# Placement and load schedule of the last two experts' down-projection weights in the MoE weight ring

A Trainium2 kernel in raw Bass, reviewed for correctness before it was run.

## The reference

~~~python
import math
import jax, jax.numpy as jnp
from jax import lax
import numpy as np
D_MODEL = 1024
BATCH = 1
SEQ = 1024
DEPTH = 1
DEC_BATCH = 8
DEC_SEQ = 1
PAST_LEN = 8192
PAGE_SIZE = 128
LRU_W = D_MODEL
LRU_HEADS = 16
LRU_BLOCK = LRU_W // LRU_HEADS
LRU_C = 8.0
CONV_W = 4
SSD_INNER = D_MODEL
SSD_HEADS = 16
SSD_HEAD_DIM = SSD_INNER // SSD_HEADS
SSD_GROUPS = 2
SSD_STATE = 128
SSD_CHUNK = 128
SSD_CONV_DIM = SSD_INNER + 2 * SSD_GROUPS * SSD_STATE
MIX_W = LRU_W + SSD_INNER
IN_COLS = 2 * LRU_W + SSD_INNER + SSD_CONV_DIM + SSD_HEADS
SPLITS = (LRU_W, 2 * LRU_W, 2 * LRU_W + SSD_INNER, 2 * LRU_W + SSD_INNER + SSD_CONV_DIM)
N_EXPERT_GROUPS = 4
EXPERTS_PER_GROUP = 8
N_EXPERTS = N_EXPERT_GROUPS * EXPERTS_PER_GROUP
TOP_K = 2
D_FF_EXPERT = D_MODEL // 2
MOE_BLOCK = 128
N_MOD = 6
LN_EPS = 1e-5
RMS_EPS = 1e-6
kernel_name = 'hymba_rglru_ssd_hmoe_step'
def layer_norm(x, g=None, b=None):
    xf = x.astype(jnp.float32)
    xc = xf - xf.mean(-1, keepdims=True)
    y = xc * lax.rsqrt((xc * xc).mean(-1, keepdims=True) + LN_EPS)
    if g is not None:
        y = y * g.astype(jnp.float32) + b.astype(jnp.float32)
    return y.astype(x.dtype)
def rms_norm(x, g):
    xf = x.astype(jnp.float32)
    y = xf * lax.rsqrt((xf * xf).mean(-1, keepdims=True) + RMS_EPS) * g.astype(jnp.float32)
    return y.astype(x.dtype)
def causal_conv(x, buf, w, b):
    L = x.shape[1]
    xp = jnp.concatenate([buf.astype(x.dtype), x], axis=1)
    y = xp[:, 0:L] * w[0]
    for k in range(1, CONV_W):
        y = y + xp[:, k:k + L] * w[k]
    return y + b, xp[:, -(CONV_W - 1):]
def rglru(x, h0, wa, ba, wx, bx, lam):
    b, L, W = x.shape
    xf = x.astype(jnp.float32)
    xb = xf.reshape(b, L, LRU_HEADS, LRU_BLOCK)
    r = jax.nn.sigmoid(jnp.einsum('blhi,hij->blhj', xb, wa.astype(jnp.float32)) + ba).reshape(b, L, W)
    i = jax.nn.sigmoid(jnp.einsum('blhi,hij->blhj', xb, wx.astype(jnp.float32)) + bx).reshape(b, L, W)
    log_a = -LRU_C * r * jax.nn.softplus(-lam.astype(jnp.float32))
    a = jnp.exp(log_a)
    u = jnp.sqrt(-jnp.expm1(2.0 * log_a)) * (i * xf)
    u = u.at[:, 0].add(a[:, 0] * h0.astype(jnp.float32))
    def combine(left, right):
        a_l, u_l = left
        a_r, u_r = right
        return a_l * a_r, a_r * u_l + u_r
    _, h = lax.associative_scan(combine, (a, u), axis=1)
    return h, h[:, -1]
def ssd_chunked(x, dt, A, bm, cm, s0):
    b, L, H, P = x.shape
    G, N = bm.shape[2], bm.shape[3]
    HG = H // G
    Q = SSD_CHUNK if L >= SSD_CHUNK else L
    nc = -(-L // Q)
    pad = nc * Q - L
    if pad:
        def padl(t):
            return jnp.pad(t, [(0, 0), (0, pad)] + [(0, 0)] * (t.ndim - 2))
        x, dt, bm, cm = padl(x), padl(dt), padl(bm), padl(cm)
    xc = x.reshape(b, nc, Q, G, HG, P)
    dtc = dt.reshape(b, nc, Q, G, HG)
    bc = bm.reshape(b, nc, Q, G, N)
    cc = cm.reshape(b, nc, Q, G, N)
    acs = jnp.cumsum(dtc * A.reshape(G, HG), axis=2)
    xdt = xc * dtc[..., None]
    causal = jnp.tril(jnp.ones((Q, Q), bool))[None, None, :, :, None, None]
    seg = acs[:, :, :, None] - acs[:, :, None, :]
    decay = jnp.where(causal, jnp.exp(jnp.where(causal, seg, 0.0)), 0.0)
    cb = jnp.einsum('bclgn,bcsgn->bclsg', cc, bc)
    y_diag = jnp.einsum('bclsgj,bcsgjp->bclgjp', cb[..., None] * decay, xdt)
    decay_end = jnp.exp(acs[:, :, -1:] - acs)
    chunk_states = jnp.einsum('bclgn,bclgj,bclgjp->bcgjpn', bc, decay_end, xdt)
    chunk_decay = jnp.exp(acs[:, :, -1])
    def step(s, inp):
        cd, cs = inp
        return cd[..., None, None] * s + cs, s
    s_fin, s_in = lax.scan(step, s0.reshape(b, G, HG, P, N),
                           (jnp.moveaxis(chunk_decay, 1, 0), jnp.moveaxis(chunk_states, 1, 0)))
    s_in = jnp.moveaxis(s_in, 0, 1)
    y_off = jnp.einsum('bclgn,bcgjpn,bclgj->bclgjp', cc, s_in, jnp.exp(acs))
    y = (y_diag + y_off).reshape(b, nc * Q, H, P)[:, :L]
    return y, s_fin.reshape(b, H, P, N)
def mixer(u, lru_conv0, lru_h0, ssd_conv0, ssd_s0, w_in, lru_conv_w, lru_conv_b, lru_wa, lru_ba,
          lru_wx, lru_bx, lru_lambda, lru_norm_g, ssd_conv_w, ssd_conv_b, ssd_dt_bias, ssd_a_log,
          ssd_d, ssd_norm_g, w_out):
    b, L, _ = u.shape
    proj = u @ w_in
    x_l, g_l, z, xbc, dt_raw = jnp.split(proj, SPLITS, axis=-1)
    x_lc, lru_conv_new = causal_conv(x_l, lru_conv0, lru_conv_w, lru_conv_b)
    h, h_last = rglru(x_lc, lru_h0, lru_wa, lru_ba, lru_wx, lru_bx, lru_lambda)
    y_l = rms_norm(h.astype(u.dtype) * jax.nn.gelu(g_l), lru_norm_g)
    xbc_c, ssd_conv_new = causal_conv(xbc, ssd_conv0, ssd_conv_w, ssd_conv_b)
    xbc_c = jax.nn.silu(xbc_c).astype(jnp.float32)
    gn = SSD_GROUPS * SSD_STATE
    xh = xbc_c[..., :SSD_INNER].reshape(b, L, SSD_HEADS, SSD_HEAD_DIM)
    bm = xbc_c[..., SSD_INNER:SSD_INNER + gn].reshape(b, L, SSD_GROUPS, SSD_STATE)
    cm = xbc_c[..., SSD_INNER + gn:].reshape(b, L, SSD_GROUPS, SSD_STATE)
    dt = jax.nn.softplus(dt_raw.astype(jnp.float32) + ssd_dt_bias.astype(jnp.float32))
    a = -jnp.exp(ssd_a_log.astype(jnp.float32))
    y, s_last = ssd_chunked(xh, dt, a, bm, cm, ssd_s0.astype(jnp.float32))
    y = (y + ssd_d.astype(jnp.float32)[:, None] * xh).reshape(b, L, SSD_INNER).astype(u.dtype)
    y_s = rms_norm(y * jax.nn.silu(z), ssd_norm_g)
    out = jnp.concatenate([y_l, y_s], axis=-1) @ w_out
    return out, (lru_conv_new, h_last.astype(u.dtype), ssd_conv_new, s_last.astype(u.dtype))
def hmoe(v, w_rg, b_rg, w_re, b_re, w_gate, w_up, w_down):
    T, D = v.shape
    vf = v.astype(jnp.float32)
    lg = vf @ w_rg.astype(jnp.float32) + b_rg.astype(jnp.float32)
    pg = jax.nn.softmax(lg, axis=-1)
    g_sel = jnp.argmax(lg, axis=-1)
    le = (vf @ w_re.astype(jnp.float32) + b_re.astype(jnp.float32)).reshape(T, N_EXPERT_GROUPS, EXPERTS_PER_GROUP)
    le_sel = jnp.take_along_axis(le, jnp.broadcast_to(g_sel[:, None, None], (T, 1, EXPERTS_PER_GROUP)), axis=1)[:, 0]
    top_v, top_i = lax.top_k(le_sel, TOP_K)
    gate = jnp.take_along_axis(pg, g_sel[:, None], axis=1) * jax.nn.softmax(top_v, axis=-1)
    eid = (g_sel[:, None] * EXPERTS_PER_GROUP + top_i).reshape(-1).astype(jnp.int32)
    tok = jnp.repeat(jnp.arange(T, dtype=jnp.int32), TOP_K)
    gw = gate.reshape(-1)
    order = jnp.argsort(eid)
    eid_s, tok_s, gw_s = eid[order], tok[order], gw[order]
    A = T * TOP_K
    counts = jnp.zeros((N_EXPERTS,), jnp.int32).at[eid].add(1)
    padded = ((counts + MOE_BLOCK - 1) // MOE_BLOCK) * MOE_BLOCK
    off = jnp.cumsum(counts) - counts
    pend = jnp.cumsum(padded)
    poff = pend - padded
    dest = poff[eid_s] + (jnp.arange(A, dtype=jnp.int32) - off[eid_s])
    NB = (A + N_EXPERTS * (MOE_BLOCK - 1) + MOE_BLOCK - 1) // MOE_BLOCK
    P = NB * MOE_BLOCK
    xpad = jnp.zeros((P, D), v.dtype).at[dest].set(v[tok_s])
    blk_e = jnp.clip(jnp.searchsorted(pend, jnp.arange(NB, dtype=jnp.int32) * MOE_BLOCK, side='right'), 0, N_EXPERTS - 1)
    def expert_block(args):
        xb, e = args
        hb = jax.nn.silu(xb @ w_gate[e]) * (xb @ w_up[e])
        return hb @ w_down[e]
    ypad = lax.map(expert_block, (xpad.reshape(NB, MOE_BLOCK, D), blk_e)).reshape(P, D)
    ys = (ypad[dest] * gw_s[:, None]).astype(v.dtype)
    return jnp.zeros((T, D), v.dtype).at[tok_s].add(ys)
def ada_mod(c, w, b):
    m = jax.nn.silu(c) @ w + b
    return m.reshape(c.shape[0], N_MOD, 1, D_MODEL)
def modulate(x, shift, scale):
    return layer_norm(x) * (1.0 + scale) + shift
def setup_inputs(seed: int = 0) -> dict:
    key = jax.random.key(seed)
    ks = iter(jax.random.split(key, 64))
    f32 = jnp.float32
    def nrm(shape, scale):
        return jax.random.normal(next(ks), shape, f32) * scale
    def unif(shape, lo, hi):
        return jax.random.uniform(next(ks), shape, f32, lo, hi)
    beta = (8.0 * DEPTH) ** -0.25
    Dp = DEPTH
    lru_a = unif((Dp, LRU_W), 0.9, 0.999) ** (1.0 / LRU_C)
    lru_lambda = jnp.log(lru_a) - jnp.log1p(-lru_a)
    dt0 = jnp.exp(unif((Dp, SSD_HEADS), math.log(1e-3), math.log(1e-1)))
    dt_bias = dt0 + jnp.log(-jnp.expm1(-dt0))
    return {
        'x_prompt': nrm((BATCH, SEQ, D_MODEL), 1.0),
        'x_sample': nrm((DEC_BATCH, DEC_SEQ, D_MODEL), 1.0),
        'c_prompt': nrm((BATCH, D_MODEL), 1.0),
        'c_sample': nrm((DEC_BATCH, D_MODEL), 1.0),
        'state_lru_conv': nrm((Dp, DEC_BATCH, CONV_W - 1, LRU_W), 1.0),
        'state_lru_h': nrm((Dp, DEC_BATCH, LRU_W), 0.5),
        'state_ssd_conv': nrm((Dp, DEC_BATCH, CONV_W - 1, SSD_CONV_DIM), 1.0),
        'state_ssd': nrm((Dp, DEC_BATCH, SSD_HEADS, SSD_HEAD_DIM, SSD_STATE), 0.5),
        'w_ada': nrm((Dp, D_MODEL, N_MOD * D_MODEL), D_MODEL ** -0.5),
        'b_ada': nrm((Dp, N_MOD * D_MODEL), 0.01),
        'w_in': nrm((Dp, D_MODEL, IN_COLS), D_MODEL ** -0.5),
        'lru_conv_w': nrm((Dp, CONV_W, LRU_W), 0.5),
        'lru_conv_b': nrm((Dp, LRU_W), 0.01),
        'lru_wa': nrm((Dp, LRU_HEADS, LRU_BLOCK, LRU_BLOCK), LRU_BLOCK ** -0.5),
        'lru_ba': nrm((Dp, LRU_HEADS, LRU_BLOCK), 0.01),
        'lru_wx': nrm((Dp, LRU_HEADS, LRU_BLOCK, LRU_BLOCK), LRU_BLOCK ** -0.5),
        'lru_bx': nrm((Dp, LRU_HEADS, LRU_BLOCK), 0.01),
        'lru_lambda': lru_lambda,
        'lru_norm_g': 1.0 + nrm((Dp, LRU_W), 0.02),
        'ssd_conv_w': nrm((Dp, CONV_W, SSD_CONV_DIM), 0.5),
        'ssd_conv_b': nrm((Dp, SSD_CONV_DIM), 0.01),
        'ssd_dt_bias': dt_bias,
        'ssd_a_log': jnp.log(unif((Dp, SSD_HEADS), 1.0, 16.0)),
        'ssd_d': 1.0 + nrm((Dp, SSD_HEADS), 0.1),
        'ssd_norm_g': 1.0 + nrm((Dp, SSD_INNER), 0.02),
        'w_out': nrm((Dp, MIX_W, D_MODEL), MIX_W ** -0.5 * beta),
        'ln1_g': 1.0 + nrm((Dp, D_MODEL), 0.02),
        'ln1_b': nrm((Dp, D_MODEL), 0.01),
        'w_rg': nrm((Dp, D_MODEL, N_EXPERT_GROUPS), D_MODEL ** -0.5),
        'b_rg': nrm((Dp, N_EXPERT_GROUPS), 0.01),
        'w_re': nrm((Dp, D_MODEL, N_EXPERTS), D_MODEL ** -0.5),
        'b_re': nrm((Dp, N_EXPERTS), 0.01),
        'w_gate': nrm((Dp, N_EXPERTS, D_MODEL, D_FF_EXPERT), D_MODEL ** -0.5),
        'w_up': nrm((Dp, N_EXPERTS, D_MODEL, D_FF_EXPERT), D_MODEL ** -0.5),
        'w_down': nrm((Dp, N_EXPERTS, D_FF_EXPERT, D_MODEL), D_FF_EXPERT ** -0.5 * beta),
        'ln2_g': 1.0 + nrm((Dp, D_MODEL), 0.02),
        'ln2_b': nrm((Dp, D_MODEL), 0.01),
    }
def reference(x_prompt, x_sample, c_prompt, c_sample, state_lru_conv, state_lru_h, state_ssd_conv,
              state_ssd, w_ada, b_ada, w_in, lru_conv_w, lru_conv_b, lru_wa, lru_ba, lru_wx, lru_bx,
              lru_lambda, lru_norm_g, ssd_conv_w, ssd_conv_b, ssd_dt_bias, ssd_a_log, ssd_d,
              ssd_norm_g, w_out, ln1_g, ln1_b, w_rg, b_rg, w_re, b_re, w_gate, w_up, w_down,
              ln2_g, ln2_b):
    alpha = (2.0 * DEPTH) ** 0.25
    xp, xs = x_prompt, x_sample
    bp = xp.shape[0]
    dtype = xp.dtype
    p_lc, p_lh, p_sc, p_ss = [], [], [], []
    s_lc, s_lh, s_sc, s_ss = [], [], [], []
    for l in range(DEPTH):
        mp = ada_mod(c_prompt, w_ada[l], b_ada[l])
        ms = ada_mod(c_sample, w_ada[l], b_ada[l])
        mix_w = (w_in[l], lru_conv_w[l], lru_conv_b[l], lru_wa[l], lru_ba[l], lru_wx[l], lru_bx[l],
                 lru_lambda[l], lru_norm_g[l], ssd_conv_w[l], ssd_conv_b[l], ssd_dt_bias[l],
                 ssd_a_log[l], ssd_d[l], ssd_norm_g[l], w_out[l])
        op, stp = mixer(modulate(xp, mp[:, 0], mp[:, 1]),
                        jnp.zeros((bp, CONV_W - 1, LRU_W), dtype),
                        jnp.zeros((bp, LRU_W), dtype),
                        jnp.zeros((bp, CONV_W - 1, SSD_CONV_DIM), dtype),
                        jnp.zeros((bp, SSD_HEADS, SSD_HEAD_DIM, SSD_STATE), dtype),
                        *mix_w)
        os_, sts = mixer(modulate(xs, ms[:, 0], ms[:, 1]),
                         state_lru_conv[l], state_lru_h[l], state_ssd_conv[l], state_ssd[l], *mix_w)
        xp = layer_norm(alpha * xp + mp[:, 2] * op, ln1_g[l], ln1_b[l])
        xs = layer_norm(alpha * xs + ms[:, 2] * os_, ln1_g[l], ln1_b[l])
        vp = modulate(xp, mp[:, 3], mp[:, 4])
        vs = modulate(xs, ms[:, 3], ms[:, 4])
        n_p = vp.shape[0] * vp.shape[1]
        f = hmoe(jnp.concatenate([vp.reshape(-1, D_MODEL), vs.reshape(-1, D_MODEL)], axis=0),
                 w_rg[l], b_rg[l], w_re[l], b_re[l], w_gate[l], w_up[l], w_down[l])
        xp = layer_norm(alpha * xp + mp[:, 5] * f[:n_p].reshape(xp.shape), ln2_g[l], ln2_b[l])
        xs = layer_norm(alpha * xs + ms[:, 5] * f[n_p:].reshape(xs.shape), ln2_g[l], ln2_b[l])
        p_lc.append(stp[0]); p_lh.append(stp[1]); p_sc.append(stp[2]); p_ss.append(stp[3])
        s_lc.append(sts[0]); s_lh.append(sts[1]); s_sc.append(sts[2]); s_ss.append(sts[3])
    return (xp, xs,
            jnp.stack(p_lc), jnp.stack(p_lh), jnp.stack(p_sc), jnp.stack(p_ss),
            jnp.stack(s_lc), jnp.stack(s_lh), jnp.stack(s_sc), jnp.stack(s_ss))
_drawn_inputs = setup_inputs
def setup_inputs(seed=0):
    import zlib
    import numpy as np
    out = dict(_drawn_inputs(seed))
    spreads = {}
    factors = {'b_ada': 3.345,
     'lru_conv_b': 3.138,
     'lru_ba': 29.557,
     'lru_bx': 8.0,
     'lru_norm_g': 58.725,
     'ssd_conv_b': 4.03,
     'ssd_d': 8.0,
     'ssd_norm_g': 27.191,
     'ln1_b': 4.948,
     'b_rg': 22.488,
     'b_re': 22.391,
     'ln2_g': 23.036,
     'ln2_b': 44.234}
    for name, (base, spread) in spreads.items():
        noise = np.random.default_rng([zlib.crc32(name.encode()), seed]).standard_normal(out[name].shape)
        drawn = base * np.exp(spread * noise) if base else spread * noise
        out[name] = __import__('jax').numpy.asarray(drawn.astype(out[name].dtype))
    for name, factor in factors.items():
        out[name] = (out[name] * factor).astype(out[name].dtype)
    return out
~~~

## The kernel before

This version passed the check below.

Parts that the change does not touch are left out, as marked.

~~~python
from contextlib import ExitStack
import numpy as np
import concourse.bass as bass
from concourse import mybir
F32 = mybir.dt.float32
F32R = mybir.dt.float32r
I32 = mybir.dt.int32
U32 = mybir.dt.uint32
ALU = mybir.AluOpType
ACT = mybir.ActivationFunctionType
AX = mybir.AxisListType
P = 128
D = 1024
KT = D // P
SEQ = 1024
NT = SEQ // P
DEC = 8
CONV = 4
HEADS = 16
HD = 64
STATE = 128
XBC = D + 4 * STATE
XT = XBC // P
COL_G, COL_Z, COL_XBC = D, 2 * D, 3 * D
COL_DT = COL_XBC + XBC
NE = 32
NG = 4
EG = NE // NG
FF = 512
CAP = 32
NOV = 64
NMOD = 6
TE = SEQ + DEC * CONV
CH = TE // 3
TU = SEQ + DEC
CU = TU // 3
S0 = SEQ + CONV - 1
ALPHA = 2.0 ** 0.25
LN_EPS = 1e-5
RMS_EPS = 1e-6
LRU_C = 8.0
# ... lines 42 to 48 left out
def build_step(nc, x_prompt, x_sample, c_prompt, c_sample, state_lru_conv, state_lru_h, state_ssd_conv,
# ... lines 50 to 55 left out
    def sb(name, shape, dt=F32, scope=None):
        return (scope or ctx).enter_context(nc.sbuf_tensor(name, shape, dt))
    def dram(name, shape, dt=F32):
        return nc.dram_tensor(name, shape, dt, kind="Internal").ap()
    with ctx:
        NTT = NT + 1
        NBLK = NE + NOV + 8
        NO_TOKEN = 4096
        QW = P // CAP
        DQ = D // QW
# ... lines 66 to 89 left out
        PS = ctx.enter_context(nc.psum_tensor("PS", [P, 8, 512], F32))
        WORDS, SPLIT = 47640, 23936
        BIG = 2 * KT * TE + 4 * D
# ... lines 93 to 136 left out
        DT, DTA, ACS, TOT, CD, DXW = [dtr[:, i, :, :] for i in range(6)]
# ... lines 138 to 144 left out
        BC = at(8448, 4, TE)
# ... lines 146 to 164 left out
        SEG, ER = [at(A0 + 2048 * i, HEADS, P) for i in range(2)]
        zst, ysC, xw, xdt = [at(18816 + 1024 * i, KT, P) for i in range(4)]
        S = [at(12672 + 1024 * i, KT, P) for i in range(2)]
# ... lines 168 to 178 left out
        NS = 6
# ... lines 180 to 185 left out
        EX = at(45184, KT, P, parts=HEADS)
# ... lines 187 to 190 left out
        def sem(name):
            s = nc.alloc_semaphore(name)
            in_first.append(s)
            return s
        WH = [at(D * i, D, base=low) for i in range(2 * KT)]
        WL = [at(D * i, D, base=big) for i in range(2 * KT)]
# ... lines 197 to 202 left out
        out_stored = ctx.enter_context(nc.semaphore("out_stored"))
        y_last = ctx.enter_context(nc.semaphore("y_last"))
        wo_loaded = [ctx.enter_context(nc.semaphore(f"wo_loaded{i}")) for i in range(4)]
# ... lines 206 to 320 left out
        with nc.Block() as block:
            @block.sync
            def _(sp):
                sp.dma_start(cin[0:1, :], c_prompt).then_inc(c_loaded, 16)
                sp.dma_start(cin[1:9, :], c_sample).then_inc(c_loaded, 16)
                def load_w(col, b):
                    sp.dma_start(wsl[b], win_t[:, :, bass.ds(col, P)]).then_inc(w_loaded[b], 16)
                def load_late(n):
                    k, chunk = n % KT, 4 * (1 + n // KT)
# ... lines 330 to 426 left out
            def _(gp):
# ... lines 428 to 459 left out
                gp.affine_select(out=EX, in_=EX, compare_op=ALU.is_ge, fill=0.0, base=HD - 1,
                                 pattern=[[-P, KT], [-1, P]], channel_multiplier=HD).then_inc(gpsimd_once, 1)
                gp.iota(itmp[:, 0:NBLK], pattern=[[1, NBLK]], base=0, channel_multiplier=0).then_inc(gc, 1)
                gp.iota(tokid, pattern=[[QW * P, NTT]], base=0, channel_multiplier=QW).then_inc(gc, 1)
                step.n += 2
# ... lines 465 to 470 left out
                step(gp.affine_select(out=tokS[:, 1, :], in_=tokS[:, 1, :], compare_op=ALU.is_ge, fill=0.0,
                                      base=SEQ + DEC - 1, pattern=[[-P, NTT]], channel_multiplier=-1))
                gp.tensor_scalar(desc[:, :], itmp[:, 0:EG], -1.0, float(EG), ALU.mult, ALU.add).then_inc(gpsimd_once, 1)
                gp.tensor_copy(eidx[:, :], itmp[:, 0:NE]).then_inc(gpsimd_once, 1)
                gp.tensor_copy(qidx[:, :], itmp[:, :]).then_inc(gpsimd_once, 1)
# ... lines 476 to 749 left out
            def _(pe):
# ... lines 751 to 801 left out
                PARTS = ((0, 0), (0, 1), (1, 0))
# ... lines 803 to 955 left out
            def _(ve):
# ... lines 957 to 1012 left out
                step(ve.tensor_scalar(lamv[2], PT1[:, :, 7], -1.0, None, ALU.mult))
                ve.tensor_tensor(lamv[0], lamv[2], PT1[:, :, 7], ALU.max).then_inc(vector_once, 1)
                ve.wait_ge(bada_loaded, 128)
                step(ve.tensor_scalar(badaP[64:128, :, :], badaP[64:128, :, :], 1.0, None, ALU.add))
# ... lines 1017 to 1060 left out
                def conv_tile(b, r, t, out):
                    ve.tensor_copy(cur2[b][:, :], PT2[:, bass.ds(t, 1), :].rearrange("p a c -> p (a c)"))\
                        .then_inc(cur_ready[b], 1)
                    ve.wait_ge(cur_ready[b], r + 1)
# ... lines 1065 to 1090 left out
                with ve.Fori(0, 2) as i:
                    for b in range(2):
                        w_low(b, i + 5)
                        conv_tile(b, i + 4, i * 2 + (8 + b),
                                  BC[:, bass.ds(i * 2 + b, 1), :].rearrange("p a t -> p (a t)"))
                w_low(0, 7)
                z_tile(0, 0)
# ... lines 1098 to 1103 left out
                step(ve.tensor_scalar(az, raw, -1.0, None, ALU.mult))
                ve.tensor_tensor(az, az, raw, ALU.max).then_inc(vector_once, 1)
                ve.wait_ge(scalar_once, DT_EXP)
                log1p_exp_minus(DT, raw, dtr[:, 6, :, :], s1, s2, q1)
# ... lines 1108 to 1163 left out
                def per_head(x, j):
                    return x[:, j, :].unsqueeze(2)
                def heads(x):
                    return x.rearrange("p k (h q) -> p (k h) q", h=2)
                def mask_products(j):
                    ve.wait_ge(cb_mm, j + 1)
# ... lines 1170 to 1266 left out
        slot_step = sb("slot_step", [P, NE])
        down_step = sb("down_step", [P, NE])
        fixed = sb("fixed", [P, NE])
        rank_at = sb("rank_at", [P, NE])
# ... lines 1271 to 1277 left out
        def at2(off, *dims, parts=P):
            return at(off, *dims, parts=parts, base=arena2)
        def at4(off, *dims, parts=P):
            return at(off, *dims, parts=parts, base=big_end)
        ySs = at4(3072, 2 * KT, 32)
        ysum = at4(4096, 2, P)
        rowint = at4(4480, P).bitcast(I32)
        V, vT, O = at2(0, D), at2(1024, KT, P), at2(2048, D)
        R0 = 3072
        gate1, ln1g, ln1b, sc2, sh2 = [at2(R0 + 1024 * i, D) for i in range(5)]
        X = [at2(8192 + 1024 * b, D) for b in range(2)]
        dpart = at4(3584, 512)
        ysD4 = at2(11264, 2, 2, 32)
        ysDq = at2(11392, 2 * KT, DEC)
        gtmp = [at2(R0 + 2048 + NE * NTT * i, NTT, NE) for i in range(7)]
        gon = at(10240, 4 * NTT, EG, base=arena2).rearrange("p (a t) e -> p a t e", a=4)
        cnt = at2(10528, 6, NE)
        key, picked, here_units, here, columns, starts = [at2(11264 + NE * i, NE, parts=NE) for i in range(6)]
        inrow = at2(0, 2 * NTT, P)
        intok = at2(R0, 2 * NTT, NBLK)
        inblk = at2(7168, 2 * NTT, NBLK)
        GU, DN = 2 * KT * FF, KT * FF
        GU_AT, DN_AT = [12288, 20480, 36864], [28672, 32768]
        wcur = ring[:, 0:GU + DN]
        FH = FF // 2
        hb = at2(5632, FH)
        hT, hth, h1 = [at2(5888 + 128 * i, 2, 2 * CAP) for i in range(3)]
        yo = [at2(6272 + DQ * b, DQ) for b in range(2)]
        xT = at2(6784, 2, P)
        xg = [at2(9040 + DQ * b, DQ) for b in range(2)]
        idxT, idxS = [at2(9552 + NBLK * i, NBLK).bitcast(I32) for i in range(2)]
        ctl = at2(9552 + 2 * NBLK, 4 * NBLK + 3 * NE + 1).bitcast(I32)
        def at5(off, *dims, parts=P):
            return at(off, *dims, parts=parts, base=ring)
        RING = 4
        xf = [at2(7040, D), at2(10496, D)] + [at5(GU_AT[1] + D * i, D) for i in range(7)]
        gate2 = at5(GU_AT[1] + 7 * D, D)
        ln2g, ln2b, gate2d = [at5(DN_AT[1] + D * i, D) for i in range(3)]
        dg = [[at5(DN_AT[1] + 3 * D + 256 * s + 128 * a, P) for a in range(2)] for s in range(RING)]
        f12 = [[at5(GU_AT[2] + 2048 * s + 1024 * a, D) for a in range(2)] for s in range(RING)]
        def sem(name):
            return ctx.enter_context(nc.semaphore("late_" + name))
# ... lines 1320 to 1327 left out
        hT_mm = sem("hT_mm")
        hT_ready = sem("hT_ready")
        yo_ready = sem("yo_ready")
        scur_ready = sem("scur_ready")
        rows2n_loaded = sem("rows2n_loaded")
        diag_ready = sem("diag_ready")
        fsum_mm = sem("fsum_mm")
        fsum_read = sem("fsum_read")
        fin_ready = sem("fin_ready")
        half_scaled = sem("half_scaled")
        halves_summed = sem("halves_summed")
        fsq_ready = sem("fsq_ready")
        fvar_ready = sem("fvar_ready")
        fstd_ready = sem("fstd_ready")
        frec_ready = sem("frec_ready")
        fc_ready = sem("fc_ready")
        y_ready = sem("y_ready")
        gu_loaded = [sem(f"gu_loaded{s}") for s in range(4)]
        dn_loaded = [sem(f"dn_loaded{s}") for s in range(3)]
        gu_here = sem("gu_here")
        dn_here = sem("dn_here")
        gate_copied = sem("gate_copied")
        up_copied = sem("up_copied")
        down_copied = sem("down_copied")
        gu_mm = sem("gu_mm")
        down_mm = sem("down_mm")
        xg_loaded = [sem(f"xg_loaded{b}") for b in range(2)]
        yo_stored = [sem(f"yo_stored{b}") for b in range(2)]
        f_loaded = [sem(f"f_loaded{s}") for s in range(RING)]
        xf_loaded = [sem(f"xf_loaded{t}") for t in range(NTT)]
        gate2d_loaded = sem("gate2d_loaded")
        y_stored = sem("y_stored")
        fl = sem("row_tile_step")
        wh_ready = sem("wh_ready")
        wl_ready = sem("wl_ready")
        yh_ready = sem("yh_ready")
        yl_ready = sem("yl_ready")
# ... lines 1365 to 1406 left out
        ROWIDX_MADE, PLAN_MADE, XG_ZEROED, AM_READY, PLACES_READY = 1, 2, 3, 5, 6
        CTL_E = 4 * NBLK
        CTL_G = CTL_E + NE
        CTL_N = CTL_G + NE
        CTL_O = CTL_N + 1
        FIRST, EVERY = 3, 3
        NBIG = (NE - FIRST) // EVERY
        SSD, LRU = 1, 0
        ORDER = [0, 1, 2, 3, NT, 4, 5, 6, 7]
        POS = {t: q for q, t in enumerate(ORDER)}
        QD = POS[NT]
        def rows_of(q):
            return DEC if q == QD else P
        def first_row(q):
            return ORDER[q] * P
        def half_done(eng, h):
            eng.wait_ge(pb_mm if h % 2 else pa_mm, POS[h // 2] + 1)
        with nc.Block() as block:
            @block.sync
            def _(sp):
# ... lines 1427 to 1457 left out
                sp.dma_start(brb[:, NG:NG + NE], b_re.to_broadcast([P, NE])).then_inc(wr_loaded, 16)
                for q in range(NTT - 1):
                    if q + 1 != QD:
                        for h in (2 * ORDER[q + 1], 2 * ORDER[q + 1] + 1):
                            if h >= 3:
                                load_half(h)
                    if q + 1 >= 2:
                        load_x(q + 1)
                def expert_at(x):
                    if x < FIRST:
                        return x
                    return sp.value_load(ctl[0:1, CTL_O + x:CTL_O + x + 1], min_val=0, max_val=NE - 1)
                def load_gate_up(x, e):
                    s, w = ((x - 1) % 3, GU_AT[(x - 1) % 3]) if x else (3, 0)
                    for i, src in enumerate((w_gate, w_up)):
                        sp.dma_start(ring[:, w + 4096 * i:w + 4096 * i + 4096].rearrange("p (q f) -> p q f", q=QW),
                                     src[0, bass.ds(e, 1)].rearrange("a (q p c) f -> p (a q) (c f)", q=QW, p=P))\
                            .then_inc(gu_loaded[s], 16)
                def load_down(x, e):
                    s, w = ((x - 1) % 2, DN_AT[(x - 1) % 2]) if x else (2, GU)
                    sp.dma_start(ring[:, w:w + DN].rearrange("p (c n) -> p c n", c=FF // P),
                                 w_down[0, bass.ds(e, 1)].rearrange("a (c p) n -> p (a c) n", p=P)).then_inc(dn_loaded[s], 16)
                def copied_down(x):
                    return sp.value_load(ctl[0:1, CTL_E + x - 1:CTL_E + x], min_val=2, max_val=NBLK)
                def copied_gate_up(x):
                    return sp.value_load(ctl[0:1, CTL_G + x - 1:CTL_G + x], min_val=2 * QW, max_val=QW * NBLK)
                sp.wait_ge(pa_mm, NTT)
                load_gate_up(0, expert_at(0))
                sp.wait_ge(pb_mm, NTT)
                load_down(0, expert_at(0))
                for x in (1, 2):
                    load_gate_up(x, expert_at(x))
                    load_down(x, expert_at(x))
                sp.wait_ge(gu_loaded[3], 32)
                sp.sem_inc(gu_here, 1)
                def gate_up_here(x):
                    sp.wait_ge(gu_loaded[(x - 1) % 3], 32 * ((x + 2) // 3))
                    sp.sem_inc(gu_here, 1)
                def down_here(x):
                    sp.wait_ge(dn_loaded[(x - 1) % 2 if x else 2], 16 * ((x + 1) // 2 if x else 1))
                    sp.sem_inc(dn_here, 1)
                def gate_up_when_copied(x, before):
                    e = expert_at(x)
                    chunks = copied_gate_up(before)
                    sp.wait_ge(gate_copied, chunks)
                    sp.wait_ge(up_copied, chunks)
                    load_gate_up(x, e)
                gate_up_here(1)
                down_here(0)
                sp.wait_ge(vector_once, IDXS_READY)
                sp.wait_ge(tensor_once, TOKS_MM)
                for b, n in ((0, 5), (1, 4)):
                    sp.wait_ge(xp1_stored[b], 16 * n)
                load_gate_up(3, expert_at(3))
                gate_up_here(2)
                down_here(1)
                gate_up_when_copied(4, 1)
                for x in range(2, NE):
                    if x + 1 < NE:
                        e = expert_at(x + 1)
                        sp.wait_ge(down_copied, copied_down(x - 1))
                        load_down(x + 1, e)
                    down_here(x)
                    if x + 1 < NE:
                        gate_up_here(x + 1)
                    if 5 <= x + 2 < NE:
                        gate_up_when_copied(x + 2, x - 1)
                chunks = copied_gate_up(NE - 3)
                sp.wait_ge(gate_copied, chunks)
                sp.wait_ge(up_copied, chunks)
                for t in range(NT):
                    sp.dma_start(xf[t], xp1_d[t * P:(t + 1) * P, :]).then_inc(xf_loaded[t], 16)
                sp.dma_start(gate2, mod_d[0:1, 5 * D:6 * D].to_broadcast([P, D])).then_inc(rows2n_loaded, 16)
                sp.dma_start(xf[NT][0:DEC, :], xp1_d[SEQ:SEQ + DEC, :]).then_inc(xf_loaded[NT], 16)
                sp.wait_ge(down_copied, copied_down(NE - 2))
                for dst, src in ((ln2g, ln2_g), (ln2b, ln2_b)):
                    sp.dma_start(dst, src.to_broadcast([P, D])).then_inc(rows2n_loaded, 16)
                sp.dma_start(gate2d[0:DEC, :], mod_d[1:9, 5 * D:6 * D]).then_inc(gate2d_loaded, 16)
                pairs = sp.value_load(ctl[0:1, CTL_N:CTL_N + 1], min_val=NE // 2 - 1, max_val=(NE + NOV) // 2 - 1)
                def load_f(t, rows):
                    for a in range(2):
                        row = a * (SEQ + DEC) + t * P
                        sp.dma_start(f12[t % RING][a][0:rows, :], f_d[row:row + rows, :])\
                            .then_inc(f_loaded[t % RING], 16)
                for b in range(2):
                    sp.wait_ge(yo_stored[b], pairs * 16 + 16)
# ... lines 1544 to 1551 left out
                        sp.dma_start(y_prompt[0, (t - 1) * P:t * P, :], xf[t - 1]).then_inc(y_stored, 16)
                sp.wait_ge(y_ready, NTT)
                sp.dma_start(y_sample[:, 0, :], xf[NT][0:DEC, :]).then_inc(y_stored, 16)
                sp.wait_ge(y_stored, 16 * NTT)
                sp.wait_ge(out_stored, 16 * 7)
            @block.gpsimd
            def _(gp):
                step = Chain(gp, gc)
                step(gp.iota(rowint, pattern=[[0, QW], [1, CAP]], base=0, channel_multiplier=0))
                step(gp.tensor_copy(rowidx[:, :], rowint))
                step(gp.iota(lane_int[:, 0:1], pattern=[[1, 1]], base=0, channel_multiplier=1))
                step(gp.memset(lane[:, 1:2], float(QW * NO_TOKEN)))
                for i in range(1, QW):
                    step(gp.memset(lane[CAP * i:CAP * i + CAP, 1:2], float(QW * NO_TOKEN + i)))
                for e in range(3):
                    step(gp.memset(slot_step[:, e::3], float(GU_AT[e % 3] - GU_AT[(e + 2) % 3])))
                for e in range(2):
                    step(gp.memset(down_step[:, e::2], float(DN_AT[e % 2] - DN_AT[(e + 1) % 2])))
                gp.tensor_copy(lane[:, 0:1], lane_int[:, 0:1]).then_inc(gpsimd_once, 1)
                big_at = rowint[:, 0:NBIG]
                small_at = rowint[:, 32:32 + (EVERY - 1) * NBIG].rearrange("p (i j) -> p i j", i=NBIG)
                middle = rank_at[:, FIRST:FIRST + EVERY * NBIG].rearrange("p (i j) -> p i j", i=NBIG)
                step(gp.iota(big_at, pattern=[[-1, NBIG]], base=FIRST + NBIG - 1, channel_multiplier=0))
                step(gp.iota(small_at, pattern=[[EVERY - 1, NBIG], [1, EVERY - 1]], base=FIRST + NBIG, channel_multiplier=0))
                step(gp.tensor_copy(rank_at[:, :], eidx[:, :]))
                step(gp.tensor_copy(middle[:, :, 0], big_at))
                step(gp.tensor_copy(middle[:, :, 1:EVERY], small_at))
                step(gp.tensor_scalar(fixed[:, :], eidx[:, :], -1.0, float(NE - 1), ALU.mult, ALU.add))
                for e in range(FIRST - 1):
                    step(gp.memset(fixed[:, e:e + 1], 2.0 ** 17 * (FIRST - e)))
                gp.memset(fixed[:, FIRST - 1:FIRST], 2.0 ** 17).then_inc(gpsimd_once, 1)
                gp.memset(ySs, 0.0).then_inc(ysd_zeroed, 1)
                gp.memset(ysD4, 0.0).then_inc(ysd_zeroed, 1)
                gp.tensor_tensor(sel[:, :, :], ident[:, 0:64].rearrange("p (n r) -> p n r", n=2)[:, :, 0:DEC],
                                 ident[:, 64:128].rearrange("p (n r) -> p n r", n=2)[:, :, 0:DEC], ALU.add).then_inc(sel_made, 1)
                for q in range(NTT):
                    r = rows_of(q)
# ... lines 1589 to 1609 left out
                gp.tensor_tensor(inblk, inblk, tokS[:, :, :].rearrange("p a t -> p (a t)").unsqueeze(2)
                                 .to_broadcast([P, 2 * NTT, NBLK]), ALU.mult).then_inc(gpsimd_once, 1)
                gp.wait_ge(gpsimd_once, XG_ZEROED)
                gp.wait_ge(vector_once, IDX_READY)
# ... lines 1614 to 1616 left out
                def gather(u, b):
                    gp.wait_ge(icur_ready, u + 1)
                    gp.sem_inc(pool_gate, 1)
                    gp.indirect_dma_start(xg[b], None, v_q, bass.IndirectOffsetOnAxis(ap=icur[b][:, :], axis=0),
                                          bounds_check=QW * (SEQ + DEC) - 1, oob_is_err=False)\
                        .then_inc(xg_loaded[b], 16)
                def scatter(u, b):
                    gp.wait_ge(yo_ready, u + 1)
                    gp.wait_ge(scur_ready, u + 1)
                    gp.sem_inc(pool_gate, 1)
                    gp.indirect_dma_start(f_q, bass.IndirectOffsetOnAxis(ap=scur[b][:, :], axis=0), yo[b], None,
                                          bounds_check=QW * 2 * (SEQ + DEC) - 1, oob_is_err=False)\
                        .then_inc(yo_stored[b], 16)
                for u in range(4):
                    gather(u, u % 2)
                gp.wait_ge(vector_once, IDXS_READY)
                pairs = gp.value_load(ctl[0:1, CTL_N:CTL_N + 1], min_val=NE // 2 - 1, max_val=(NE + NOV) // 2 - 1)
                for u in range(2):
                    gather(u + 4, u)
# ... lines 1636 to 1643 left out
            def _(act):
# ... lines 1645 to 1664 left out
                def pa_out(q):
                    act.wait_ge(pa_mm, q + 1)
                    act.wait_ge(rs_ready, q + 1)
                    if q == QD:
                        act.activation(dpart, PS[:, 0, :], ACT.Copy, scale=rs[q % 2][:, 0:1]).then_inc(pa_read, 1)
                        return
                    if q == QD + 1:
                        act.wait_ge(v_ready, q)
# ... lines 1673 to 1752 left out
                def gate_look(u):
                    act.reg_mov(ahead[0], act.value_load(ctl[0:1, bass.ds(u, 1)], min_val=0, max_val=1))
                    act.reg_mov(ahead[1], act.value_load(ctl[0:1, bass.ds(u + NBLK, 1)], min_val=1, max_val=NE))
                    act.reg_mov(ahead[2], act.value_load(ctl[0:1, bass.ds(u + 2 * NBLK, 1)], min_val=GU_AT[0],
                                                         max_val=GU_AT[2]))
                def gate_copy(before):
                    new = act.snap(ahead[0], min_val=0, max_val=1)
                    with act.If(new > 0):
                        here = act.snap(ahead[1], min_val=1, max_val=NE)
                        w = act.snap(ahead[2], min_val=GU_AT[0], max_val=GU_AT[2])
                        act.wait_ge(gu_here, here)
                        for q in range(QW):
                            if q == 2:
                                hb_out(before)
                            act.wait_ge(gu_mm, before * QW + (q + 1))
                            act.activation(wcur[:, 1024 * q:1024 * q + 1024], ring[:, bass.ds(w + 1024 * q, 1024)],
                                           ACT.Copy).then_inc(gate_copied, 1)
                    with act.If(new < 1):
                        act.wait_ge(gate_copied, before * QW + QW)
                        act.sem_inc(gate_copied, QW)
                        hb_out(before)
                act.wait_ge(vector_once, CTL_READY)
                pairs = act.value_load(ctl[0:1, CTL_N:CTL_N + 1], min_val=NE // 2 - 1, max_val=(NE + NOV) // 2 - 1)
                act.wait_ge(gu_here, 1)
                act.sem_inc(gate_copied, QW)
                gate_look(1)
                gate_copy(0)
# ... lines 1780 to 1819 left out
            def _(pe):
                def out_slab(q, h, k):
# ... lines 1822 to 1826 left out
                    for a, b in PARTS:
                        for n in range(2):
                            mm = pe.matmul(PS[:, bank + n, :], (yh[h % 2], yl3[h % 3])[a][:, k, :],
                                           (WH, WL)[b][i][:, 512 * n:512 * n + 512],
                                           start=(k == 0 and (a, b) == PARTS[0]),
                                           stop=(k == KT - 1 and (a, b) == PARTS[-1]))
                    return mm
                def square_sums(q):
                    pe.wait_ge(rsq_ready, q)
# ... lines 1836 to 1859 left out
                PARTS = ((0, 0), (0, 1), (1, 0))
                TURNS = {(1, 1, 6): 0, (2, 1, 6): 1, (3, 1, 6): 2, (QD + 1, 0, 6): 3, (QD + 2, 0, 2): 4,
                         (6, 1, 6): 5, (7, 1, 6): 6, (8, 1, 6): 7}
                LOGITS = {(2, 1, 0): 0, (3, 1, 0): 1, (QD + 1, 1, 4): 3, (QD + 2, 1, 0): 4, (7, 1, 0): 5, (8, 1, 0): 6}
# ... lines 1864 to 1911 left out
                A = gtmp[2].rearrange("p t e -> p (t e)")
# ... lines 1913 to 1937 left out
                def gate_up(u):
                    pe.wait_ge(xT_ready, u + 1)
                    pe.wait_ge(hb_ready, u)
                    for q in range(QW):
                        pe.wait_ge(gate_copied, u * QW + (q + 1))
                        pe.wait_ge(up_copied, u * QW + (q + 1))
                        for c in range(2):
                            for g in range(4):
# ... lines 1946 to 2003 left out
            def _(ve):
# ... lines 2005 to 2024 left out
                def add_halves(q):
# ... lines 2026 to 2028 left out
                    if q == QD:
                        ve.wait_ge(drow_loaded, 16)
                        ve.tensor_tensor(o2, PS[0:r, 2:4, :], o2, ALU.mult).then_inc(pb_read, 1)
                        ve.wait_ge(pb_read, q + 1)
                        return
                    ve.wait_ge(pa_read, q + 1)
                    ve.scalar_tensor_tensor(out=o2, in0=PS[:, 2:4, :], scalar=rs[q % 2][:, 1:2], in1=o2,
# ... lines 2036 to 2121 left out
                def first_of_max(x, n, top, tmp, red, out):
                    wide = lambda a: a.unsqueeze(2).to_broadcast([P, NTT, n])
                    step(ve.tensor_reduce(top, x, AX.X, ALU.max))
                    step(ve.tensor_tensor(tmp, x, wide(top), ALU.is_equal))
                    step(ve.tensor_tensor(tmp, tmp, desc[:, EG - n:EG].unsqueeze(1).to_broadcast([P, NTT, n]), ALU.mult))
                    step(ve.tensor_reduce(red, tmp, AX.X, ALU.max))
                    step(ve.tensor_tensor(out, tmp, wide(red), ALU.is_equal))
                gmax, red, m1, m2, ed, se, den, g1v = [gsm[:, i, :] for i in range(8)]
# ... lines 2130 to 2165 left out
                ROUND = 1.5 * 2.0 ** 23 * CAP
                step(ve.tensor_scalar(n_e, n_e, 1.0, -1.0 - (CAP - 1) / 2, ALU.max, ALU.add))
                step(ve.tensor_scalar(n_e, n_e, ROUND, None, ALU.add))
                step(ve.tensor_scalar(nov, n_e, -ROUND, None, ALU.add))
# ... lines 2170 to 2185 left out
                step(ve.tensor_tensor_scan(bend, onesE, nov, 0.0, ALU.mult, ALU.add))
                step(ve.scalar_tensor_tensor(out=bend, in0=eidx[:, :], scalar=float(CAP), in1=bend,
                                             op0=ALU.mult, op1=ALU.add))
                step(ve.tensor_tensor(bstart, bend, nov, ALU.subtract))
# ... lines 2190 to 2205 left out
                ve.wait_ge(v_stored, 16 * NTT)
                step(ve.scalar_tensor_tensor(out=inblk, in0=qidx[:, :].unsqueeze(1).to_broadcast([P, 2 * NTT, NBLK]),
                                             scalar=float(CAP), in1=start_of.unsqueeze(2).to_broadcast([P, 2 * NTT, NBLK]),
                                             op0=ALU.mult, op1=ALU.is_equal))
                step(ve.tensor_tensor(intok.rearrange("p (a t) q -> p a t q", a=2),
                                      inblk.rearrange("p (a t) q -> p a t q", a=2), tokv[:, :].unsqueeze(1).unsqueeze(3).to_broadcast([P, 2, NTT, NBLK]),
                                      ALU.mult))
                ve.wait_ge(gpsimd_once, ROWIDX_MADE)
# ... lines 2214 to 2217 left out
                step(ve.tensor_scalar(n_e[:, 0:1], n_e[:, 0:1], ROUND / CAP, None, ALU.add))
                step(ve.tensor_scalar(ctl[0:1, CTL_N:CTL_N + 1], n_e[0:1, 0:1], -ROUND / CAP, None, ALU.add))
                step(ve.tensor_scalar(bend[:, NE - 1:NE], bend[:, NE - 1:NE], float(NBLK), None, ALU.add))
                step(ve.tensor_scalar(spare, bend, lane[:, 0:1], None, ALU.is_le))
                step(ve.tensor_tensor(n_e, spare, slot_step[:, :], ALU.mult))
                step(ve.tensor_reduce(unit_of[:, 2:3], n_e, AX.X, ALU.add))
                step(ve.tensor_tensor(n_e, spare, down_step[:, :], ALU.mult))
                step(ve.tensor_reduce(unit_of[:, 3:4], n_e, AX.X, ALU.add))
                step(ve.tensor_reduce(unit_of[:, 1:2], spare, AX.X, ALU.add))
# ... lines 2227 to 2229 left out
                ve.wait_ge(tensor_once, TOKT_MM)
                ve.tensor_scalar(idxT[:, :], PS[:, 2, 0:NBLK], lane[:, 1:2], None, ALU.add).then_inc(vector_once, 1)
                ve.wait_ge(vector_once, IDX_READY)
                for u in range(2):
                    ve.tensor_copy(icur[u][:, :], idxT[:, u:u + 1]).then_inc(icur_ready, 1)
                step(ve.tensor_scalar(ctl[0:1, CTL_E:CTL_G], bend[0:1, :], 1.0, None, ALU.add))
                step(ve.tensor_scalar(ctl[0:1, CTL_G:CTL_N], bend[0:1, :], float(QW), float(QW), ALU.mult, ALU.add))
                step(ve.tensor_copy(ctl[0:1, CTL_O:CTL_O + NE], PS[0:1, 6, 0:NE]))
                ve.wait_ge(tensor_once, CTL_MM)
                step(ve.tensor_copy(ctl[0:1, 0:NBLK], PS[0:1, 5, 0:NBLK]))
                step(ve.tensor_scalar(ctl[0:1, NBLK:2 * NBLK], PS[0:1, 5, P:P + NBLK], 1.0, None, ALU.add))
                step(ve.tensor_scalar(ctl[0:1, 2 * NBLK:3 * NBLK], PS[0:1, 5, 2 * P:2 * P + NBLK], float(GU_AT[2]), None, ALU.add))
                ve.tensor_scalar(ctl[0:1, 3 * NBLK:4 * NBLK], PS[0:1, 5, 3 * P:3 * P + NBLK], float(DN_AT[1]), None, ALU.add)\
                    .then_inc(vector_once, 1)
                half = PS[:, 4, 0:2 * P].rearrange("p (c m r) -> p c m r", c=2, m=2)
# ... lines 2245 to 2256 left out
                def gather_rows(u, b):
                    ve.tensor_copy(icur[b][:, :], idxT[:, bass.ds(u, 1)]).then_inc(icur_ready, 1)
                def scatter_rows(u, j, b):
                    ve.wait_ge(yo_stored[b], j * 16)
                    ve.tensor_copy(scur[b][:, :], idxS[:, bass.ds(u, 1)]).then_inc(scur_ready, 1)
                ahead = [ve.alloc_register(f"up_{n}") for n in ("new", "here", "at")]
                behind = [ve.alloc_register(f"down_{n}") for n in ("new", "here")]
# ... lines 2264 to 2267 left out
                def up_look_first(u):
                    ve.reg_mov(ahead[0], ve.value_load(ctl[0:1, bass.ds(u, 1)], min_val=0, max_val=1))
                    ve.reg_mov(ahead[1], ve.value_load(ctl[0:1, bass.ds(u + NBLK, 1)], min_val=1, max_val=NE))
                    ve.reg_mov(ahead[2], ve.value_load(ctl[0:1, bass.ds(u + 2 * NBLK, 1)], min_val=GU_AT[0],
                                                       max_val=GU_AT[2]))
                def up_copy(u, before):
                    new = ve.snap(ahead[0], min_val=0, max_val=1)
                    with ve.If(new > 0):
                        here = ve.snap(ahead[1], min_val=1, max_val=NE)
                        w = ve.snap(ahead[2], min_val=GU_AT[0], max_val=GU_AT[2])
                        ve.wait_ge(gu_here, here)
                        for q in range(QW):
                            if q == 2:
                                x_out(u)
                            ve.wait_ge(gu_mm, before * QW + (q + 1))
                            ve.tensor_copy(wcur[:, 4096 + 1024 * q:5120 + 1024 * q],
                                           ring[:, bass.ds(w + (4096 + 1024 * q), 1024)]).then_inc(up_copied, 1)
                    with ve.If(new < 1):
                        ve.sem_inc(up_copied, QW)
                        x_out(u)
                def down_copy(u):
                    new = ve.snap(behind[0], min_val=0, max_val=1)
                    with ve.If(new > 0):
                        here = ve.snap(behind[1], min_val=1, max_val=NE)
                        w = ve.value_load(ctl[0:1, bass.ds(u + 3 * NBLK, 1)], min_val=DN_AT[0], max_val=DN_AT[1])
                        ve.wait_ge(dn_here, here)
                        ve.wait_ge(down_mm, u)
                        ve.tensor_copy(wcur[:, GU:GU + DN], ring[:, bass.ds(w, DN)]).then_inc(down_copied, 1)
                    with ve.If(new < 1):
                        ve.sem_inc(down_copied, 1)
                ve.wait_ge(gu_here, 1)
                ve.sem_inc(up_copied, QW)
                ve.wait_ge(dn_here, 1)
                ve.sem_inc(down_copied, 1)
                x_out(0)
                gather_rows(2, 0)
                ve.wait_ge(tensor_once, TOKS_MM)
                ve.tensor_scalar(idxS[:, :], PS[:, 7, 0:NBLK], lane[:, 1:2], None, ALU.add).then_inc(vector_once, 1)
                up_look_first(1)
                up_copy(1, 0)
                gather_rows(3, 1)
                up_look(2)
                ve.wait_ge(vector_once, IDXS_READY)
# ... lines 2311 to 2317 left out
                ve.wait_ge(vector_once, CTL_READY)
                pairs = ve.value_load(ctl[0:1, CTL_N:CTL_N + 1], min_val=NE // 2 - 1, max_val=(NE + NOV) // 2 - 1)
                with ve.Fori(1, pairs) as j:
                    for b in range(2):
# ... lines 2322 to 2375 left out
_INS = ['x_prompt', 'x_sample', 'c_prompt', 'c_sample', 'state_lru_conv', 'state_lru_h', 'state_ssd_conv',
# ... lines 2377 to 2380 left out
_OUTS = [('y_prompt', (1, SEQ, D)), ('y_sample', (DEC, 1, D)),
# ... lines 2382 to 2385 left out
def kernel(**inputs):
# ... lines 2387 to 2392 left out
    for name in _INS:
        a = _np.ascontiguousarray(inputs[name])
        arrays[f"in_{name}_dram"] = a
        args.append(nc.dram_tensor(f"in_{name}_dram", a.shape, _mybir.dt.from_np(a.dtype), kind="ExternalInput").ap())
    for name, shape in _OUTS:
        args.append(nc.dram_tensor(f"out_{name}_dram", shape, _mybir.dt.float32, kind="ExternalOutput").ap())
    build_step(nc, *args)
    r = _run(nc, [arrays], core_ids=[0])
    return tuple(r.results[0][f"out_{name}_dram"] for name, _ in _OUTS)
~~~

## The change

The sync engine streams each expert's gate, up and down weights into SBUF ring slots ahead of use, and a down load normally waits until the down weights two experts earlier have been copied out. The change gives the down weights of the last two experts in the order places of their own inside a gate/up slot, `LATE_DN`, with their own load semaphores. They can then be fetched as soon as expert `NE - 4` has had its gate and up weights copied, without waiting for the two ordinary down slots. `down_step` and the bounds of the vector engine's `value_load` are adjusted so that `down_copy` reads the new addresses.

~~~diff
--- before.py
+++ after.py
@@ -1297,8 +1297,9 @@
         intok = at2(R0, 2 * NTT, NBLK)
         inblk = at2(7168, 2 * NTT, NBLK)
         GU, DN = 2 * KT * FF, KT * FF
         GU_AT, DN_AT = [12288, 20480, 36864], [28672, 32768]
+        LATE_DN = [GU_AT[(NE - 5) % 3], GU_AT[(NE - 5) % 3] + 4096]
         wcur = ring[:, 0:GU + DN]
         FH = FF // 2
         hb = at2(5632, FH)
         hT, hth, h1 = [at2(5888 + 128 * i, 2, 2 * CAP) for i in range(3)]
@@ -1342,9 +1343,9 @@
         frec_ready = sem("frec_ready")
         fc_ready = sem("fc_ready")
         y_ready = sem("y_ready")
         gu_loaded = [sem(f"gu_loaded{s}") for s in range(4)]
-        dn_loaded = [sem(f"dn_loaded{s}") for s in range(3)]
+        dn_loaded = [sem(f"dn_loaded{s}") for s in range(5)]
         gu_here = sem("gu_here")
         dn_here = sem("dn_here")
         gate_copied = sem("gate_copied")
         up_copied = sem("up_copied")
@@ -1472,10 +1473,16 @@
                     for i, src in enumerate((w_gate, w_up)):
                         sp.dma_start(ring[:, w + 4096 * i:w + 4096 * i + 4096].rearrange("p (q f) -> p q f", q=QW),
                                      src[0, bass.ds(e, 1)].rearrange("a (q p c) f -> p (a q) (c f)", q=QW, p=P))\
                             .then_inc(gu_loaded[s], 16)
+                def down_place(x):
+                    if x == 0:
+                        return 2, GU
+                    if x >= NE - 2:
+                        return x - NE + 5, LATE_DN[x - NE + 2]
+                    return (x - 1) % 2, DN_AT[(x - 1) % 2]
                 def load_down(x, e):
-                    s, w = ((x - 1) % 2, DN_AT[(x - 1) % 2]) if x else (2, GU)
+                    s, w = down_place(x)
                     sp.dma_start(ring[:, w:w + DN].rearrange("p (c n) -> p c n", c=FF // P),
                                  w_down[0, bass.ds(e, 1)].rearrange("a (c p) n -> p (a c) n", p=P)).then_inc(dn_loaded[s], 16)
                 def copied_down(x):
                     return sp.value_load(ctl[0:1, CTL_E + x - 1:CTL_E + x], min_val=2, max_val=NBLK)
@@ -1493,9 +1500,9 @@
                 def gate_up_here(x):
                     sp.wait_ge(gu_loaded[(x - 1) % 3], 32 * ((x + 2) // 3))
                     sp.sem_inc(gu_here, 1)
                 def down_here(x):
-                    sp.wait_ge(dn_loaded[(x - 1) % 2 if x else 2], 16 * ((x + 1) // 2 if x else 1))
+                    sp.wait_ge(dn_loaded[down_place(x)[0]], 16 * ((x + 1) // 2 if 0 < x < NE - 2 else 1))
                     sp.sem_inc(dn_here, 1)
                 def gate_up_when_copied(x, before):
                     e = expert_at(x)
                     chunks = copied_gate_up(before)
@@ -1512,17 +1519,25 @@
                 gate_up_here(2)
                 down_here(1)
                 gate_up_when_copied(4, 1)
                 for x in range(2, NE):
-                    if x + 1 < NE:
+                    if x + 1 < NE - 2:
                         e = expert_at(x + 1)
                         sp.wait_ge(down_copied, copied_down(x - 1))
+                        load_down(x + 1, e)
+                    if x + 1 == NE - 2:
+                        e = expert_at(x + 1)
+                        chunks = copied_gate_up(NE - 4)
+                        sp.wait_ge(gate_copied, chunks)
+                        sp.wait_ge(up_copied, chunks)
                         load_down(x + 1, e)
                     down_here(x)
                     if x + 1 < NE:
                         gate_up_here(x + 1)
                     if 5 <= x + 2 < NE:
                         gate_up_when_copied(x + 2, x - 1)
+                    if x + 2 == NE - 1:
+                        load_down(x + 2, expert_at(x + 2))
                 chunks = copied_gate_up(NE - 3)
                 sp.wait_ge(gate_copied, chunks)
                 sp.wait_ge(up_copied, chunks)
                 for t in range(NT):
@@ -1566,8 +1581,10 @@
                 for e in range(3):
                     step(gp.memset(slot_step[:, e::3], float(GU_AT[e % 3] - GU_AT[(e + 2) % 3])))
                 for e in range(2):
                     step(gp.memset(down_step[:, e::2], float(DN_AT[e % 2] - DN_AT[(e + 1) % 2])))
+                step(gp.memset(down_step[:, NE - 3:NE - 2], float(LATE_DN[0] - DN_AT[(NE - 4) % 2])))
+                step(gp.memset(down_step[:, NE - 2:NE - 1], float(LATE_DN[1] - LATE_DN[0])))
                 gp.tensor_copy(lane[:, 0:1], lane_int[:, 0:1]).then_inc(gpsimd_once, 1)
                 big_at = rowint[:, 0:NBIG]
                 small_at = rowint[:, 32:32 + (EVERY - 1) * NBIG].rearrange("p (i j) -> p i j", i=NBIG)
                 middle = rank_at[:, FIRST:FIRST + EVERY * NBIG].rearrange("p (i j) -> p i j", i=NBIG)
@@ -2288,9 +2305,9 @@
                 def down_copy(u):
                     new = ve.snap(behind[0], min_val=0, max_val=1)
                     with ve.If(new > 0):
                         here = ve.snap(behind[1], min_val=1, max_val=NE)
-                        w = ve.value_load(ctl[0:1, bass.ds(u + 3 * NBLK, 1)], min_val=DN_AT[0], max_val=DN_AT[1])
+                        w = ve.value_load(ctl[0:1, bass.ds(u + 3 * NBLK, 1)], min_val=min(DN_AT + LATE_DN), max_val=max(DN_AT + LATE_DN))
                         ve.wait_ge(dn_here, here)
                         ve.wait_ge(down_mm, u)
                         ve.tensor_copy(wcur[:, GU:GU + DN], ring[:, bass.ds(w, DN)]).then_inc(down_copied, 1)
                     with ve.If(new < 1):
~~~

## The check

The check is the build for the chip, then a run in the instruction-level simulator with its race detector on. The run must end, and the outputs must be finite and agree with the reference within bounds. The ways it can end:

A. it passes
B. a data race: two accesses to the same memory (SBUF, PSUM or DRAM) that nothing orders, a PSUM bank conflict among them
C. a semaphore race: a wait that different increments can meet, or an increment or clear that is not ordered with a wait and can change what the wait sees
D. deadlock or hang: instructions wait on each other for ever, whether the build finds the cycle, the simulator stops, or the run times out
E. NaN or inf turns up in an output or on the way
F. wrong values: finite, but they differ from the reference by more than the check allows
G. a read of memory that was never written or still holds another tile's data, or an access out of bounds
H. the build refuses the kernel: no space, an operand or instruction that the hardware rules do not allow, or a check of the builder such as low-precision accumulation
I. the chip stops the program with an error

## The review, before the run

**Ring geometry.** `GU_AT` is [12288, 20480, 36864] with 8192 words per slot. `DN_AT` is [28672, 32768] with 4096 words each. Position x ≥ 1 in the expert order puts its gate/up in slot `(x - 1) % 3`. The last four positions are therefore 28 in slot 0, 29 in slot 1, 30 in slot 2 and 31 in slot 0 again.

`LATE_DN` uses `GU_AT[(NE - 5) % 3]`. Since 27 % 3 = 0, down 30 goes to words 12288..16384 and down 31 to 16384..20480. Together they fill slot 0, which still has one more tenant: the gate/up of position 31.

**SP at x = 29, in issue order:**
- It waits for expert 28's gate and up copies. `load_down(30)` then starts a DMA into 12288..16384 on `dn_loaded[3]`. That write is ordered after the reads of expert 28's weights.
- `down_here(29)` waits on `dn_loaded[0]` for 16 × 15. `gate_up_here(30)` waits on `gu_loaded[2]` for 32 × 10. Neither waits on `dn_loaded[3]`; its only wait is `down_here(30)`, one trip later.
- `gate_up_when_copied(31, 28)` waits for the copy counts already met, then loads w_gate into 12288..16384 and w_up into 16384..20480. The gate DMA writes the same bytes as the down 30 DMA, with no completion wait between them.
- `if x + 2 == NE - 1` issues `load_down(31)` into 16384..20480 directly behind the w_up DMA. There is no wait at all between these two writes.

Being on one queue does not help. The Trainium skill's page "DMA: Bandwidth & Descriptors" says that DMAs on the same engine or queue are not ordered, and that only the completion semaphore orders them.

**Readers.** Even with the writes landing in issue order, the readers are exposed. `up_copy` of expert 31 reads 16384..20480 after `gu_here`, which follows `gu_loaded[0]` only, while `load_down(31)` may still be writing there. `down_copy` of expert 30 reads 12288..16384 after `dn_here`, which does not cover the gate 31 DMA. If every DMA landed in order, expert 30 would use gate weights as down weights, and expert 31 would use down weights as up weights. The values would be wrong as well.

**Checked and found safe:**
- Semaphore counts: `dn_loaded[0]` gets 15 loads (1, 3, …, 29) and `dn_loaded[1]` gets 14 (2, …, 28). `dn_loaded[2]`, `[3]` and `[4]` get one each. All match `down_here`.
- `gu_loaded[0]` gets eleven loads of 32, matching 32 × (33 // 3).
- `down_step`: column 29 moves from `DN_AT[0]` to `LATE_DN[0]` and column 30 on to `LATE_DN[1]`. That agrees with `down_place`. Offsets from `DN_AT[1]` are -20480 and -16384, exact in fp32.
- The two new memsets go through `step` and precede the `gpsimd_once` increment.
- Bounds: `value_load` allows 12288..32768, and 32768 + 4096 stays inside the ring.
- Deadlock: the wait for expert 28's gate/up copy now precedes `down_here(29)`. That copy needs `gu_here` for 28 and the down weights of earlier experts, all signalled by then.
- Tail: `xf[2]` to `xf[8]` and `gate2` fill slot 1 after expert 29 is copied. The `DN_AT[1]` reuse waits for `copied_down(NE - 2)`, which is later than the slot's last reader, expert 28.

**Least trusted place:** `LATE_DN` together with `gate_up_when_copied(x + 2, x - 1)` at x = 29. Slot 0 is treated as free after expert 28 although expert 31 loads into it. No gate/up slot is free until expert 29 has been copied, and that slot 1 then goes to `xf`. The loads are unconditional straight-line SP code, so the conflict arises whatever the routing.

Chances: A 2%, B 90%, C 1%, D 1%, E 0.5%, F 4%, G 0.5%, H 1%, I 0%.

Forecast: B

## The result

The version failed with a data race.

~~~text
RaceCondition: Single-core race (core 0)
WRITE(ring) without proper synchronization with prior op WRITE(ring) that updates late_dn_loaded3 to 16, but this WRITE only waited on late_dn_loaded3 >= 0 since its last clear or decrement (18 increments before that are not counted). Both are SDMA packets (numbered per (queue, engine) ring, over the whole run, in the order their producers registered them): prior is packets on HWDGE queue of SP (qSPDynamicHW) engines 0,1,2,3,4,5,6,7,8,9,10,11,12,13,14,15 (#272 on engine 0); current is packets on HWDGE queue of SP (qSPDynamicHW) engines 0,1,2,3,4,5,6,7,8,9,10,11,12,13,14,15 (#273 on engine 0):  [cut]
Prior Instruction I-7798 :  SP DMACopy out=[dt.float32@ring_set+12288:[[45056, 128], [1024, 4], [1, 1024]], R64[SP_bcreg0_lo:SP_bcreg0_hi]] in=[dt.float32@in_w_down_dram_set:R[SP_tmp_7796][[1024, 128], [131072, 4], [1, 1024]], R64[SP_bcreg0_lo:SP_bcreg0_hi]] queue=qSPDynamicHW mode=Copy oob_is_err=True cce_op=AluOpType.bypass single_packet=False ant_dge_precooked=True  update:S[late_dn_loaded3]+=16
Current Instruction I-7827 :  SP DMACopy out=[dt.float32@ring_set+12288:[[45056, 128], [1024, 4], [1, 1024]], R64[SP_bcreg0_lo:SP_bcreg0_hi]] in=[dt.float32@in_w_gate_dram_set:R[SP_tmp_7825][[1024, 128], [131072, 4], [1, 1024]], R64[SP_bcreg0_lo:SP_bcreg0_hi]] queue=qSPDynamicHW mode=Copy oob_is_err=True cce_op=AluOpType.bypass single_packet=False ant_dge_precooked=True  update:S[late_gu_loaded0]+=16
~~~

## Why

**The fault.** One ring slot is given to three loads at once. The added line `LATE_DN = [GU_AT[(NE - 5) % 3], GU_AT[(NE - 5) % 3] + 4096]` evaluates to 27 % 3 = 0, so the two places start at words 12288 and 16384. Together they cover all 8192 words of `GU_AT[0]`. `load_gate_up` puts position x in `GU_AT[(x - 1) % 3]`, so position 31 has slot 0 as well (30 % 3 = 0). Slot 0 is therefore not free once expert 28 has been copied; it has one more tenant.

**Order on the sync engine in the trip x = 29:**
1. `if x + 1 == NE - 2:` holds. After waiting for `copied_gate_up(NE - 4)`, that is expert 28, `load_down(30)` is issued. `down_place(30)` returns semaphore 30 − 32 + 5 = 3 and word 12288.
2. `down_here(29)` waits on `dn_loaded[0]`, and `gate_up_here(30)` waits on `gu_loaded[2]`. Neither looks at `dn_loaded[3]`.
3. `gate_up_when_copied(31, 28)` waits for the same expert 28 counts, which are already met. It then issues w_gate to word 12288 and w_up to word 16384, on `gu_loaded[0]`.
4. `load_down(31)` goes to word 16384 with no wait behind the w_up load.

The first wait on `dn_loaded[3]` is `down_here(30)`, one trip later.

**The message.** The prior write is an SP copy from w_down to `ring_set+12288` that updates `late_dn_loaded3`. Only `load_down(30)` uses that semaphore. The current write is an SP copy from w_gate to the same `ring_set+12288`, updating `late_gu_loaded0`. Both cover 4096 words on 128 partitions. In code order the slot 0 gate load after `load_down(30)` is position 31's, so this is step 1 against step 3. The words "only waited on late_dn_loaded3 >= 0" say that the second write waited for no completion of the first.

**What has nothing to do with it.** The new `down_step` memsets, the wider `value_load` bounds and the extra `dn_loaded` semaphores agree with `down_place`. They follow the bad placement consistently.

**Repair.** No repair is shown. The one best supported is to take the change back: the last two down loads return to `DN_AT[(x - 1) % 2]` behind `copied_down(x - 1)`. The version before did this and passed.

Waiting on `dn_loaded[3]` before step 3 would remove this report but not the fault: the load that overwrites expert 30's down weights would still be issued before `down_copy` may read them (not run). Waiting there for expert 30's down copy instead would hang. That copy needs `dn_here`, which `down_here(30)` raises only in the next trip of the same sync stream (not run).

To keep the idea, the places could lie in slot 1 behind `copied_gate_up(NE - 3)`. The tail loads of `xf[2]` to `xf[8]` and `gate2`, which now use slot 1, would then have to move or wait until both late down copies are done (not run).

**Not settled.** The run stopped at the first pair. The overlap of `load_down(31)` with w_up, the races with the readers and the wrong weights follow from the code but appear in no message. The parenthesis "18 increments before that are not counted" is not explained by the code shown.

## On a chip

Yes, it would do harm on a chip. The Trainium skill's page "DMA: Bandwidth & Descriptors" states that DMAs on the same engine or queue are not ordered and that only the completion semaphore orders them, so the slot could hold a mix of down and gate weights. By the code, even writes landing in issue order, and before the copies read the slot, would leave expert 30 with gate weights as its down weights and expert 31 with down weights as its up weights; no chip run is shown.

## The review in hindsight

The forecast and the cause were both right. The deciding step was to work out the slot index of `LATE_DN` (27 % 3 = 0), list the slots of positions 28 to 31, and find position 31 in the same slot. The review then walked the sync engine's trip x = 29 in issue order and noted that "its only wait is `down_here(30)`, one trip later".

The first pair it named, w_gate of position 31 over the down weights of position 30 at words 12288..16384, is the pair in the tool's message. It also saw that landing in order would still give wrong values, and put the race at 90% against 4% for wrong values. Its counts for `dn_loaded`, `gu_loaded` and `down_step` hold up against the code. No real flaw shows.

## What to carry to other kernels

When a buffer is lent to a new user near the end of a rotation, list every later tenant of that slot by evaluating the index for the last few trips. The tenant that the new wait names may not be the last one, and where a compute engine reads the borrowed data, as here, a later tenant's load must not be issued until that data has been read. Then check, for each pair of DMAs writing the same bytes, that the first one is known complete before the second is issued, for instance by a wait on the first one's completion semaphore, since sharing a queue gives no order between two writes. Before adding such a wait, check that the first data has also been consumed by then, or the wait merely hides an overwrite.
